# A change to a kernel

A Trainium2 kernel in raw Bass. Each change is traced through the code before it is run; then its result is given, and at the end why.

## The inputs

From the reference program:

~~~python
D_MODEL = 1024
BATCH = 1
SEQ = 1024
DEPTH = 1
DEC_BATCH = 8
DEC_SEQ = 4
PAST_LEN = 1024
PAGE_SIZE = 128
HEAD_DIM = 128
HEADS_PER_GROUP = 4
GROUP_WINDOWS = (128, 512, 2048)
GROUP_DILATIONS = (1, 4, 16)
N_GROUPS = 3
N_HEADS_A = N_GROUPS * HEADS_PER_GROUP
ATT_WIDTH = N_HEADS_A * HEAD_DIM
MERGE_WIDTH = HEADS_PER_GROUP * HEAD_DIM
ATT_SCALE = HEAD_DIM ** -0.5
LRU_WIDTH = D_MODEL
LRU_BLOCKS = 16
LRU_BLOCK = LRU_WIDTH // LRU_BLOCKS
CONV_WIDTH = 4
RG_C = 8.0
D_FF = 4 * D_MODEL
PLE_DIM = 256
REL_BUCKETS = 32
REL_MAX_DIST = 2048
NORM_EPS = 1e-6
NEG_INF = -1e30
SPLITS = (ATT_WIDTH, 2 * ATT_WIDTH, 3 * ATT_WIDTH, 3 * ATT_WIDTH + LRU_WIDTH,
          3 * ATT_WIDTH + 2 * LRU_WIDTH, 3 * ATT_WIDTH + 2 * LRU_WIDTH + D_MODEL)
IN_WIDTH = 3 * ATT_WIDTH + 2 * LRU_WIDTH + 2 * D_MODEL
kernel_name = 'dilated_swa_rglru_hybrid_step'
~~~

The reference program's inputs, by name, type and shape:

~~~text
x_prompt: float32 [1, 1024, 1024]
x_sample: float32 [8, 4, 1024]
p_prompt: float32 [1, 1, 1024, 256]
p_sample: float32 [1, 8, 4, 256]
cache_kv1: float32 [1, 8, 128, 2, 4, 128]
cache_kv2: float32 [1, 8, 512, 2, 4, 128]
cache_kv3: float32 [1, 8, 1024, 2, 4, 128]
state_conv: float32 [1, 8, 3, 1024]
state_lru: float32 [1, 8, 1024]
rel_bias: float32 [32, 12]
g_mix: float32 [1, 1024]
w_in: float32 [1, 1024, 8704]
g_q: float32 [1, 128]
g_k: float32 [1, 128]
w_oa: float32 [1, 512, 1024]
w_conv: float32 [1, 4, 1024]
b_conv: float32 [1, 1024]
w_rg_a: float32 [1, 16, 64, 64]
b_rg_a: float32 [1, 1024]
w_rg_i: float32 [1, 16, 64, 64]
b_rg_i: float32 [1, 1024]
lam: float32 [1, 1024]
w_ob: float32 [1, 1024, 1024]
w_o: float32 [1, 1024, 1024]
g_mlp: float32 [1, 1024]
w_up: float32 [1, 1024, 4096]
w_down: float32 [1, 4096, 1024]
g_ple: float32 [1, 1024]
w_ple_gate: float32 [1, 1024, 1024]
w_ple_in: float32 [1, 256, 1024]
~~~

## The kernel

This version passes the check below. Parts that the changes do not touch are left out, as marked.

~~~python
import math
from contextlib import ExitStack
import numpy as np
import concourse.bass as bass
from concourse import mybir
ALU = mybir.AluOpType
ACT = mybir.ActivationFunctionType
F32 = mybir.dt.float32
F32R = mybir.dt.float32r
AX_X = mybir.AxisListType.X
P = 128
D = 1024
KD = D // P
NP_ = 1024
DB, DS = 8, 4
NS = DB * DS
T = NP_ + NS
NCH = 3
CH = T // NCH
HD = 128
HG = 4
NG = 3
# ... lines 23 to 58 left out
def bias_selection():
    sel = np.zeros((BUCKETS + 1, NG, TB), np.float32)
    for g, dil in enumerate(DIL):
        def fill(at, slot):
            if slot is None:
# ... lines 64 to 84 left out
def build(nc, a):
    with ExitStack() as ctx:
        cursor = [16512]
        def alloc(name, shape, dt=F32):
            size = 4 * int(np.prod(shape[1:]))
# ... lines 90 to 126 left out
        for n in ("sel_loaded p_loaded wp_loaded vec_loaded const ident_done relb_done bias_psum bias_copied bias_stored table_stored "
                  "p_hi p_lo wp_hi wp_lo pin pev pe0_stored pe1_stored lam_a lam_v sq_x sum_x tot_x ln_x rs_x h h_hi h_lo").split():
            shared["S"][n] = sem("p_" + n)
# ... lines 130 to 160 left out
def prologue(nc, ctx, a, shared):
# ... lines 162 to 168 left out
    S = shared["S"]
# ... lines 170 to 191 left out
    def c3(ap):
        return ap.rearrange("p (c t) -> p c t", c=NCH)
# ... lines 194 to 241 left out
    def scalar(act):
        def square(k):
# ... lines 244 to 246 left out
            act.activation(sq[:, k % 2], X[:, k], ACT.Square).then_inc(S["sq_x"], 1)
# ... lines 248 to 255 left out
        def inverse_root(c):
            act.wait_ge(S["ln_x"], c + 1)
            act.activation(rstd[:, part(c)], rstd[:, part(c)], ACT.Exp, scale=-0.5).then_inc(S["rs_x"], 1)
# ... lines 259 to 301 left out
        for x in range(n, NCH * KD):
            split_h(*divmod(x, KD))
    def vector(dve):
        def add_square(k):
            dve.wait_ge(S["sq_x"], k + 1)
            if k == 1:
                dve.tensor_tensor(ssum[:], sq[:, 0], sq[:, 1], ALU.add).then_inc(S["sum_x"], 2)
            else:
                dve.wait_ge(S["sum_x"], k)
                dve.tensor_tensor(ssum[:], ssum[:], sq[:, k % 2], ALU.add).then_inc(S["sum_x"], 1)
        def scale_h(c, k):
            dve.wait_ge(S["rs_x"], c + 1)
            dve.scalar_tensor_tensor(out=X[:, k, part(c)], in0=X[:, k, part(c)], scalar=vcol("g_mix", k), in1=rstd[:, part(c)],
                                     op0=ALU.mult, op1=ALU.mult).then_inc(S["h"], 1)
# ... lines 316 to 323 left out
        def split(name, dst, src, hi, k):
            dve.wait_ge(S[name + "_hi"], k + 1)
            dve.tensor_tensor(dst[:, k], src[:, k], hi[:, k].bitcast(F32), ALU.subtract).then_inc(S[name + "_lo"], 1)
# ... lines 327 to 338 left out
        for c in range(NCH):
# ... lines 340 to 344 left out
    def tensor(pe):
        def embed(m):
# ... lines 347 to 354 left out
            for k in range(PKD):
                for w, x in ((wp_hi, p_lo), (wp_hi, p_hi), (wp_lo, p_hi)):
                    for c in range(NCH):
                        ins = pe.matmul(ps[s][:, c, 0:CH], w[:, k, m * P:(m + 1) * P], x[:, k, c * CH:(c + 1) * CH],
                                        start=k == 0 and x is p_lo, stop=k == PKD - 1 and w is wp_lo)
# ... lines 360 to 383 left out
        pe.wait_ge(S["ln_x"], NCH)
    return dict(sync=sync, gpsimd=gpsimd, scalar=scalar, vector=vector, tensor=tensor)
def attention(nc, ctx, a, shared):
# ... lines 387 to 409 left out
    vc_at = (0, 8 * T, 4 * KD * T - 4 * CSLOT[2] * HD)
    vc = [nc.alloc_sbuf_tensor_at(f"vcache{g}", [P, CSLOT[g], HD], F32, offset=shared["x_at"] + vc_at[g]) for g in range(NG)]
    assert 4 * CSLOT[0] * HD <= vc_at[1] and vc_at[1] + 4 * CSLOT[1] * HD <= vc_at[2]
    bias = alloc("bias", [P, 2 * P])
    bias_s = alloc("bias_s", [NS, NS + P])
    bias_n = alloc("bias_n", [NS, DS])
    same_seq = alloc("same_seq", [NS, NS])
    lt_s = alloc("lt_s", [P, NS])
    L = alloc("L", [P, 2, 2, 2 * P])
    pt = alloc("pt", [P, 4, P])
    vals = alloc("vals", [P, NS])
    mix = alloc("mix", [P, NG, SLOTS])
    mix_one = alloc("mix_one", [P, SLOTS])
    nmax = alloc("nmax", [P, 2])
    rsum = alloc("rsum", [P, 2])
    m_all = alloc("m_all", [P, NG * SLOTS])
    s_all = alloc("s_all", [P, NG * SLOTS])
    lse = alloc("lse", [P, NG * SLOTS])
    lse_row = alloc("lse_row", [NG * SLOTS, P])
    o_at = shared["cursor"][0]
    o0 = [alloc(f"o0_{n}", [P, T]) for n in range(2)]
    o1, o2 = alloc("o1", [P, T]), alloc("o2", [P, T])
    e_at = shared["cursor"][0]
    e = alloc("e_bc", [P, NG, T])
    alloc("probs_end", [P, NS * P - NG * T])
    probs = nc.alloc_sbuf_tensor_at("probs_bc", [P, NS, P], F32, offset=e_at)
    assert shared["cursor"][0] - e_at >= 4 * NS * P
    assert shared["cursor"][0] <= 229344, shared["cursor"][0]
    att_hi = nc.alloc_sbuf_tensor_at("att_hi", [P, HG, T], F32R, offset=hi_at)
    att_raw = nc.alloc_sbuf_tensor_at("att_raw", [P, HG, T], F32, offset=lo_at)
    att_lo = nc.alloc_sbuf_tensor_at("att_lo", [P, HG, T], F32R, offset=lo_at)
    shared.update(att_hi=att_hi, att_lo=att_lo, lo_at=lo_at, hi_at=hi_at, o_at=o_at, e_at=e_at, gqk=gqk, same_seq=same_seq,
                  m_all=m_all, s_all=s_all, L=L)
    assert hi_at - lo_at >= 4 * HG * T
    S = shared["S"]
    for n in ("w0_loaded w1_loaded whi wlo bias_loaded kc0_loaded kc1_loaded vc_loaded k_stored v_stored lse_stored e_loaded "
              "att_stored att_loaded att_hi att_lo once init2 initp proj sq_done ssum ln_done rs_done normed ones_done sq_hi_done sq_lo_done v_out vt_psum vt_done ga_out "
              "s_psum newb max_done nmax_done exp_done rcp_done p_norm pt_psum pt_ready o_psum o_ready new_used lt_ready "
              "kc_used lns lse_done lse_psum lse_copied mix_loaded mix_max sub ex mix_sum rec mixed mix_stored prod comb_a "
              "comb").split():
        S[n] = sem("at_" + n)
    earlier = {"probs_stored": ("once", 32), "probs_loaded": ("wp_lo", PKD), "vals_prod": ("p_hi", PKD), "vals_sum": ("wp_hi", PKD),
               "vals_done": ("sq_x", KD)}
    S.update({n: S[old] for n, (old, count) in earlier.items()})
    def since(name, n):
        return S[name], earlier[name][1] + n
    def wait(eng, name, n):
        if n > 0:
            eng.wait_ge(*since(name, n)) if name in earlier else eng.wait_ge(S[name], n)
    def turn(s):
        return 2 * (s // NG) + s % NG - 1
    def o_of(j, g):
        return (o0[j % 2], o1, o2)[g]
    def rows(i):
        return P if i < TL else NS
    def in_token_order(t, g):
        return t[:, 0:NP_] if g == 0 else t[:, 0:NP_].rearrange("p (r m) -> p m r", r=STRIDE[g])
    def in_group_order(t, g):
        return t[:, 0:NP_] if g == 0 else t[:, 0:NP_].rearrange("p (m r) -> p r m", r=STRIDE[g])
    def shaped(t, g, order):
        if g == 0:
            return t[:, 0:NP_]
        return t[:, 0:NP_].rearrange("p (m r) -> p m r", r=STRIDE[g]) if order == "token" else \
            t[:, 0:NP_].rearrange("p (r m) -> p r m", r=STRIDE[g])
    def chunk_places(dst, src, g, c):
        if g == 0:
            return [(dst[:, c * CH:(c + 1) * CH], slice(0, CH))]
        R, n = STRIDE[g], min(NP_ - c * CH, CH)
        at = c * CH // R
        out = [(dst[:, 0:NP_].rearrange("p (r m) -> p m r", r=R)[:, at:at + n // R], slice(0, n))]
        if c == NCH - 1:
            out.append((dst[:, NP_:T], slice(n, CH)))
        return out
    def as_placed(src, at, g):
        s = src[:, at]
        return s if g == 0 or at.stop - at.start == NS else s.rearrange("p (m r) -> p m r", r=STRIDE[g])
    A_K = (1, 2, 1)
    def upto(per_group, s):
        return sum(per_group) * (s // NG) + sum(per_group[:s % NG])
    def keys(g, u):
        prev = (g == 0 and u > 0) or (g == 1 and u % 2 == 1)
        return (u - 1, 2) if prev else (u, 1)
    def pair_units(p):
        return (2 * p, 2 * p + 1) if p < PAIRS - 1 else (TL,)
# ... lines 494 to 506 left out
    def lagged(cur, nxt, i, lag):
        return before(nxt if nxt is not None else cur + 1, i, lag)
    pj = [shared["ps"][0][:, c] for c in range(NCH)]
    pN, pS, pPT = (shared["ps"][1][:, c] for c in range(NCH))
    pO, pX = (shared["pair"][:, c] for c in range(2))
    pLT, pSS, pLSE = pX[:, 0:NS], pX[0:NS, P:2 * P + NS], pX[0:NG * SLOTS, 384:512]
    def sync(sp):
# ... lines 514 to 532 left out
        def load_cache(s, i):
# ... lines 534 to 538 left out
            if i == 3:
                if s < NG:
                    sp.wait_ge(S["h_hi"], NCH * KD)
                    sp.wait_ge(S["h_lo"], NCH * KD)
                if g:
                    wait(sp, "vals_done", max(turn(s) - 1, 0))
# ... lines 545 to 582 left out
        def store_mix(jj):
            sp.wait_ge(S["mixed"], jj + 1)
            wait(sp, "e_loaded", 16 * NG * jj)
# ... lines 586 to 588 left out
        def load_weights(jj):
            sp.wait_ge(S["mix_stored"], 32 * (jj + 1))
            sp.wait_ge(*since("vals_done", 2 * (jj + 1)))
            for g in range(NG):
                sp.dma_start(e[:, g], bass.AP(mix_dram.tensor, mix_dram.offset + g * T, [[0, P], [1, T]])).then_inc(S["e_loaded"], 16)
# ... lines 594 to 597 left out
        def load_probs(s):
            wait(sp, "probs_stored", 16 * (turn(s) + 1))
            wait(sp, "comb", s // NG)
            wait(sp, "vals_done", turn(s))
            sp.dma_start(probs[:].rearrange("p s k -> p (s k)"),
                         bass.AP(probs_dram.tensor, probs_dram.offset, [[0, P], [1, NS * P]])).then_inc(S["probs_loaded"], 16)
        def body(cur, nxt, i):
            if i % 3 == 0:
                load_w(3 * nxt + i // 3 + 2)
            if cur is not None:
                j, g = divmod(cur, NG)
                if 0 < cur <= NSTEP and g != 1 and i == 0:
                    load_probs(cur - 1)
                if cur < NSTEP and g and i == SLOTS - 1:
                    store_probs(cur)
                if cur == NSTEP and i == 2:
                    reload_heads()
                if i == 0 and cur < NSTEP:
                    store_kv(cur, 1)
                    load_bias(cur)
                if g == 0 and j:
                    if i == 1:
                        store_lse(j - 1)
                    elif i == 3:
                        load_mix(j - 1)
                    elif i == 8:
                        store_mix(j - 1)
                if i == 6 and g == 1 and 0 < j < HG:
                    wait(sp, "comb", j)
                    sp.dma_start(att_dram[j], o0[(j - 1) % 2][:]).then_inc(S["att_stored"], 16)
                if cur < NSTEP and i < 4:
                    load_cache(cur, i)
                if i == 1 and g == 1 and j:
                    load_weights(j - 1)
            if nxt < NSTEP and i == SLOTS - 1:
                store_kv(nxt, 0)
        def reload_heads():
            wait(sp, "o_psum", PAIRS * NSTEP)
            wait(sp, "v_stored", 16 * upto(A_K, NSTEP))
            wait(sp, "att_stored", 16 * (HG - 1))
            for j in range(HG - 1):
                sp.dma_start(att_raw[:, j], att_dram[j + 1]).then_inc(S["att_loaded"], 16)
        walk(body)
        wait(sp, "k_stored", 16 * upto(A_K, NSTEP))
        wait(sp, "v_stored", 16 * upto(A_K, NSTEP))
    def gpsimd(pool):
        def split_lo(b):
# ... lines 645 to 653 stand in the diff
            act.wait_ge(S[f"w{b % 2}_loaded"], 16 * (b // 2 + 1))
            wait(act, "proj", 3 * (b - 1))
            nk = KD if b < NQ else HG
            act.activation(w_hi[:, b % 2, 0:nk], w_raw[:, b % 2, 0:nk], ACT.Copy).then_inc(S["whi"], 1)
        def square(s, i):
            n = 6 * s + i
            act.wait_ge(S["proj"], SLOTS * s + i + 1)
            wait(act, "ssum", n - 1)
            act.activation(sq[:, n % 2], pj[i % 3][:, 0:CH], ACT.Square).then_inc(S["sq_done"], 1)
            wait(act, "normed", n - 1)
            act.wait_ge(S["sq_done"], n + 1)
            act.activation(sq_hi[:, n % 2], sq[:, n % 2], ACT.Copy).then_inc(S["sq_hi_done"], 1)
        def inverse_rms(s, i):
            n = 6 * s + i
            act.wait_ge(S["ssum"], n + 1)
            inv = rs[:, n % 2]
            act.activation(inv, pN[:, 0:CH], ACT.Ln, bias=c_eps[:], scale=1.0 / HD).then_inc(S["ln_done"], 1)
            act.wait_ge(S["ln_done"], n + 1)
            act.activation(inv, inv, ACT.Exp, scale=-0.5).then_inc(S["rs_done"], 1)
        def copy_v(s, i):
            c = i - 6
            act.wait_ge(S["proj"], SLOTS * s + i + 1)
            if c == 0:
                wait(act, "vt_psum", 3 * s)
                wait(act, "v_stored", 16 * upto(A_K, s))
            for dst, at in chunk_places(vT, pj[i % 3], s % NG, c):
                ins = act.activation(dst, as_placed(pj[i % 3], at, s % NG), ACT.Copy)
            ins.then_inc(S["v_out"], 1)
        def exps(s, p):
            g = s % NG
            act.wait_ge(S["nmax_done"], PAIRS * s + p + 1)
            for x, u in enumerate(pair_units(p)):
                r = rows(u)
                n = keys(g, u)[1] * P if u < TL else NS + CK[g]
                l = L[0:r, p % 2, x, 0:n]
                col = g * SLOTS + u
                ins = act.activation(l, l, ACT.Exp, bias=nmax[0:r, x:x + 1], accum_out=s_all[0:r, col:col + 1])
            ins.then_inc(S["exp_done"], 1)
        def copy_pt(s, p):
# ... lines 693 to 711 left out
        def body(cur, nxt, i):
            core = cur is not None and cur < NSTEP
# ... lines 714 to 716 left out
            if lag is not None:
# ... lines 718 to 724 left out
            if lag is not None and lag[0] < NSTEP and lag[1] < 6:
# ... lines 726 to 728 left out
            if cur is not None:
# ... lines 730 to 742 left out
        def copy_gate(s, i):
            m, c = divmod(SLOTS * (s - NSTEP) + i, NCH)
            act.wait_ge(S["proj"], SLOTS * s + i + 1)
            act.wait_ge(S["o_psum"], PAIRS * (NSTEP - 2))
            if m >= 2:
                act.wait_ge(*since("vals_done", 2 * HG if m >= 6 else 2 * HG - 1))
            act.activation(X[:, m, c * CH:(c + 1) * CH], pj[i % 3][:, 0:CH], ACT.Copy).then_inc(S["ga_out"], 1)
        def split_head(j):
# ... lines 751 to 755 left out
            else:
                wait(act, "comb", HG)
            src = att_raw[:, j] if j < HG - 1 else o0[j % 2][:]
# ... lines 759 to 763 left out
    def vector(dve):
# ... lines 765 to 770 left out
        def decay(part):
            y, z, z2, acc = lt[:, 1], lt[:, 2], lt[:, 3], lt[:, 4]
            if part == 0:
                dve.wait_ge(S["lam_a"], 2)
                chain(dve.tensor_scalar(z2, y, 2.0, None, ALU.add))
                chain(dve.reciprocal(acc, z2))
                chain(dve.tensor_tensor(z, y, acc, ALU.mult))
                chain(dve.tensor_tensor(z2, z, z, ALU.mult))
                chain(dve.tensor_scalar(acc, z2, 1.0 / 17, 1.0 / 15, ALU.mult, ALU.add))
            elif part < 4:
                for odd in ((13, 11), (9, 7, 5), (3, 1))[part - 1]:
                    chain(dve.tensor_tensor(acc, acc, z2, ALU.mult))
                    chain(dve.tensor_scalar(acc, acc, 1.0 / odd, None, ALU.add))
            else:
                chain(dve.tensor_tensor(acc, acc, z, ALU.mult))
                chain(dve.tensor_scalar(lt[:, 5], vec[:, VEC["lam"]:VEC["lam"] + KD], 0.0, 8.0, ALU.min, ALU.mult))
                chain(dve.tensor_scalar(acc, acc, -16.0, None, ALU.mult))
                chain(dve.tensor_tensor(clam[:], lt[:, 5], acc, ALU.add))
# ... lines 789 to 792 left out
        def normalise(s, i):
            j, g = divmod(s, NG)
            kind, c = divmod(i, NCH)
# ... lines 796 to 803 left out
            if i == NCH:
                wait(dve, "k_stored", 16 * upto(A_K, max(s - 1, 0)))
            for dst, at in chunk_places(qkt[s % 2][:, kind], None, g, c):
                ins = dve.scalar_tensor_tensor(out=dst, in0=as_placed(pj[i % 3], at, g), scalar=gqk[:, kind:kind + 1],
                                               in1=as_placed(rs[:, n % 2], at, g), op0=ALU.mult, op1=ALU.mult)
# ... lines 809 to 821 left out
        def scale_probs(s, p):
# ... lines 823 to 829 left out
            for x, u in enumerate(us):
                nk = keys(g, u)[1] * P if u < TL else NS + CK[g]
                l = L[0:r, p % 2, x, 0:nk]
                ins = dve.tensor_scalar(l, l, rsum[0:r, x:x + 1], None, ALU.mult)
            ins.then_inc(S["p_norm"], 1)
        def maxima(s, p):
            g = s % NG
            n = PAIRS * s + p
            us = pair_units(p)
            if p == 0:
                wait(dve, "bias_loaded", 16 * 3 * (s + 1))
                new = bias_s[:, 0:NS].rearrange("p (b t) -> p b t", t=DS)
                dve.tensor_tensor(new, bias_n[:].unsqueeze(1).to_broadcast([NS, DB, DS]),
                                  same_seq[:].rearrange("p (b t) -> p b t", t=DS), ALU.add).then_inc(S["newb"], 1)
                dve.wait_ge(S["newb"], s + 1)
            dve.wait_ge(S["s_psum"], n + 1)
            wait(dve, "pt_psum", PAIRS * s if p == 0 else n - 1)
            if p == 0 and s and g != 1:
                wait(dve, "probs_stored", 16 * (turn(s - 1) + 1))
            wait(dve, "exp_done", n)
            dve.memset(nmax[:], 0.0)
            for x, u in enumerate(us):
                r, nb = rows(u), keys(g, u)[1]
                if u == TL:
                    nk = NS + CK[g]
                    src, b = pSS[:, 0:nk], bias_s[:, 0:nk]
                else:
                    nk = nb * P
                    src = pS[:, x * 256:x * 256 + nk]
                    b = bias[:, 2 * P - nk:2 * P]
                col = g * SLOTS + u
                ins = dve.tensor_tensor_reduce(L[0:r, p % 2, x, 0:nk], src, b, 1.0, -3.0e38, ALU.add, ALU.max,
                                               m_all[0:r, col:col + 1])
            ins.then_inc(S["max_done"], 1)
            dve.wait_ge(S["max_done"], n + 1)
            r, col = rows(us[0]), g * SLOTS + us[0]
            dve.tensor_scalar(nmax[0:r, 0:len(us)], m_all[0:r, col:col + len(us)], -1.0, None, ALU.mult).then_inc(S["nmax_done"], 1)
        def copy_out(s, p):
            j, g = divmod(s, NG)
# ... lines 869 to 874 stand in the diff
            j, g = divmod(s, NG)
            n = turn(s)
            at = slice(q * NS // 4, (q + 1) * NS // 4)
            cols = NS // CSLOT[g]
            if q == 0:
                dve.wait_ge(*since("probs_loaded", 16 * (n + 1)))
                dve.wait_ge(S["vc_loaded"], 16 * (s + 1))
                wait(dve, "vals_done", n)
            p = probs[:, at].rearrange("p (c x) k -> p c x k", x=cols)
            c = vc[g][:, q * CSLOT[g] // 4:(q + 1) * CSLOT[g] // 4].unsqueeze(2).to_broadcast([P, CSLOT[g] // 4, cols, P])
            dve.tensor_tensor(p, p, c, ALU.mult).then_inc(S["vals_prod"], 1)
            dve.wait_ge(*since("vals_prod", 4 * n + q + 1))
            dve.reduce_sum(vals[:, at], probs[:, at], AX_X).then_inc(S["vals_sum"], 1)
            if q == 3:
                dve.wait_ge(*since("vals_sum", 4 * (n + 1)))
                dve.wait_ge(S["o_ready"], PAIRS * (s + 1))
                o = o_of(j, g)
                dve.tensor_tensor(o[:, NP_:T], o[:, NP_:T], vals[:], ALU.add).then_inc(S["vals_done"], 1)
        def lse_rows(jj):
            dve.wait_ge(S["lns"], jj + 1)
            dve.tensor_tensor(lse[:], lse[:], m_all[:], ALU.add).then_inc(S["lse_done"], 1)
            dve.wait_ge(S["lse_psum"], jj + 1)
            wait(dve, "lse_stored", 16 * jj)
            dve.tensor_copy(lse_row[:], pLSE).then_inc(S["lse_copied"], 1)
        def over_groups(op, jj, done):
            dve.tensor_tensor(mix_one[:], mix[:, 0], mix[:, 1], op).then_inc(S[done], 1)
            dve.wait_ge(S[done], 2 * jj + 1)
            dve.tensor_tensor(mix_one[:], mix_one[:], mix[:, 2], op).then_inc(S[done], 1)
            dve.wait_ge(S[done], 2 * jj + 2)
        def one():
            return mix_one[:].unsqueeze(1).to_broadcast([P, NG, SLOTS])
        def less_max(jj):
            dve.wait_ge(S["mix_loaded"], 16 * (NG + 1) * (jj + 1))
            over_groups(ALU.max, jj, "mix_max")
            dve.tensor_tensor(mix[:], mix[:], one(), ALU.subtract).then_inc(S["sub"], 1)
        def divide(jj):
            dve.wait_ge(S["ex"], jj + 1)
            over_groups(ALU.add, jj, "mix_sum")
            dve.reciprocal(mix_one[:], mix_one[:]).then_inc(S["rec"], 1)
            dve.wait_ge(S["rec"], jj + 1)
            dve.tensor_tensor(mix[:], mix[:], one(), ALU.mult).then_inc(S["mixed"], 1)
        def weigh(jj, g):
            dve.wait_ge(S["e_loaded"], 16 * NG * (jj + 1))
            if g:
                dve.wait_ge(*since("vals_done", 2 * jj + g))
            dst = o_of(jj, g)
            if g == 0:
                dve.tensor_tensor(dst[:], dst[:], e[:, g], ALU.mult).then_inc(S["prod"], 1)
            else:
                dve.tensor_tensor(shaped(dst, g, "group"), shaped(dst, g, "group"), in_group_order(e[:, g], g), ALU.mult)
                dve.tensor_tensor(dst[:, NP_:T], dst[:, NP_:T], e[:, g, NP_:T], ALU.mult).then_inc(S["prod"], 1)
        def combine(jj, part):
            if part == 0:
                dve.wait_ge(S["prod"], 3 * jj + 2)
            else:
                dve.wait_ge(S["prod"], 3 * (jj + 1))
                dve.wait_ge(S["comb_a"], jj + 1)
            g, done = ((1, "comb_a"), (2, "comb"))[part]
            dst, og = o0[jj % 2], o_of(jj, g)
            dve.tensor_tensor(shaped(dst, g, "token"), shaped(dst, g, "token"), in_token_order(og, g), ALU.add)
            dve.tensor_tensor(dst[:, NP_:T], dst[:, NP_:T], og[:, NP_:T], ALU.add).then_inc(S[done], 1)
        def split_head(j):
            dve.wait_ge(S["att_hi"], j + 1)
            if j == HG - 1:
                wait(dve, "o_psum", PAIRS * NSTEP)
            src = att_raw[:, j] if j < HG - 1 else o0[j % 2][:]
            dve.tensor_tensor(att_lo[:, j], src, att_hi[:, j].bitcast(F32), ALU.subtract).then_inc(S["att_lo"], 1)
        def body(cur, nxt, i):
            core = cur is not None and cur < NSTEP
            if core and 0 <= i - 3 < PAIRS:
                scale_probs(cur, i - 3)
            lag = lagged(cur, nxt, i, 1)
            if lag is not None and lag[0] < NSTEP and lag[1] < 6:
                square_rest(*lag)
            lag = lagged(cur, nxt, i, 2)
            if lag is not None and lag[0] < NSTEP and lag[1] < 6:
                normalise(*lag)
            if cur is None and i >= 4:
                decay(i - 4)
            if core and i < 3:
                copy_values(cur, i)
            if cur is not None:
                if core and 0 <= i - 2 < PAIRS:
                    maxima(cur, i - 2)
                if core and 0 <= i - 4 < PAIRS - 1:
                    copy_out(cur, i - 4)
                if 1 <= cur <= NSTEP and i == 3:
                    copy_out(cur - 1, PAIRS - 1)
                if 0 < cur <= NSTEP and cur % NG != 1 and 4 <= i < 8:
                    cached_values(cur - 1, i - 4)
                if cur == NSTEP and i in (5, 6, 7):
                    split_head(i - 5)
                j, g = divmod(cur, NG)
                if g == 0 and j and i == 1:
                    lse_rows(j - 1)
                if g == 0 and j:
                    if i == 5:
                        less_max(j - 1)
                    elif i == 7:
                        divide(j - 1)
                if g == 1 and j:
                    if i == 3:
# ... lines 977 to 985 stand in the diff
        dve.memset(mix[:], 0.0).then_inc(S["init2"], 1)
        dve.wait_ge(S["init2"], 2)
        dve.tensor_copy(ones_r[:], ones[:]).then_inc(S["ones_done"], 1)
        walk(body)
        split_head(HG - 1)
    def tensor(pe):
        pe.wait_ge(S["initp"], 3)
        def project(s, i, between):
            b, c = 3 * s + i // 3, i % 3
            if c == 0:
                pe.wait_ge(S["wlo"], b + 1)
            if s >= NSTEP:
                n = SLOTS * (s - NSTEP) + i
                if n < 3:
                    wait(pe, "v_out", 3 * (s - 1) + i + 1)
                else:
                    wait(pe, "ga_out", n - 2)
            elif i < 3:
                wait(pe, "v_out", 3 * (s - 1) + i + 1)
            else:
                wait(pe, "normed", 6 * s + i - 3 + 1)
            for k in range(KD):
                if k == 2 and between is not None and between[0] < NSTEP and between[1] < 6:
                    square_sums(*between)
                if s == 0 and i < 3:
                    pe.wait_ge(S["h_lo"], KD * c + k + 1)
                for w, x in ((w_hi, act_lo), (w_hi, act_hi), (w_lo, act_hi)):
                    ins = pe.matmul(pj[c][:, 0:CH], w[:, b % 2, k], x[:, k, c * CH:(c + 1) * CH],
                                    start=k == 0 and x is act_lo, stop=k == KD - 1 and w is w_lo)
            ins.then_inc(S["proj"], 1)
        def square_sums(s, i):
            n = 6 * s + i
            if n == 0:
                pe.wait_ge(S["ones_done"], 1)
            pe.wait_ge(S["sq_hi_done"], n + 1)
            pe.wait_ge(S["sq_lo_done"], n + 1)
            wait(pe, "ln_done", n)
            pe.matmul(pN[:, 0:CH], ones_r[:], sq_lo[:, n % 2], start=True, stop=False)
# ... lines 1024 to 1111 left out
        def body(cur, nxt, i):
            core = cur is not None and cur < NSTEP
# ... lines 1114 to 1116 left out
            if cur is not None:
# ... lines 1118 to 1187 left out
        self.slot, self.before, count = {}, {}, [0, 0]
# ... lines 1189 to 1201 left out
def dense(nc, ctx, a, shared):
# ... lines 1203 to 1210 left out
    G = [alloc(f"tmp{n}", [P, T]) for n in range(4)]
# ... lines 1212 to 1216 left out
    def region(at, end):
        place = [at]
        def sub(name, shape, dt=F32):
            t = nc.alloc_sbuf_tensor_at(name, shape, dt, offset=place[0])
            place[0] += (4 * int(np.prod(shape[1:])) + 31) // 32 * 32
# ... lines 1222 to 1251 left out
    ol = {o: placed(f"op{o}_lo", lo_at[o], [P, 4, TH], F32R) for o in range(7)}
    ot = {o: placed(f"op{o}_raw", lo_at[o], [P, 4, TH]) for o in (4, 5)}
    stage = [placed(f"hid_stage{y}", at, [P, 8, TH]) for y, at in
             enumerate((spare_at, shared["x_at"], shared["x_at"] + 4 * tile))]
    hraw = placed("hid_raw", spare_at, [P, 4, T])
    ring_at = shared["x_at"] + KD * tile
    up_raw = [placed(f"up_raw{y}", at, [P, 4, 4, P]) for y, at in enumerate((ring_at, g_at))]
    dn_raw = [placed(f"dn_raw{y}", at, [P, 4, 2, P]) for y, at in enumerate((ring_at + 4096, g_at))]
    up_sum = placed("up_sum", g_at + 2 * tile, [P, 2, 4, P])
    dn_sum = placed("dn_sum", g_at + 2 * tile, [P, 2, 2, P])
    up_hi, up_lo = (placed(n, ring_at + at, [P, 4, 4, P], F32R) for n, at in (("up_hi", 8192), ("up_lo", 16384)))
    dn_hi, dn_lo = (placed(n, ring_at + at, [P, 8, 2, P], F32R) for n, at in (("dn_hi", 8192), ("dn_lo", 16384)))
    gt_hi = placed("gt_hi", g_at + 3 * tile, [P, KD, P], F32R)
    gt_lo = placed("gt_lo", g_at + 4096, [P, KD, P], F32R)
    h3_hi = [placed(f"h3_hi{k}", (hi_at[k] if k < 6 else (spare_at, hi_at[6])[k - 6]), [P, T], F32R) for k in range(KD)]
    h3_lo = [placed(f"h3_lo{k}", (lo_at[k] if k < 6 else (spare_at + tile, lo_at[6])[k - 6]), [P, T], F32R) for k in range(KD)]
    sq_last = placed("sq_last", spare_at + 2 * tile, [P, T])
    ssq3 = placed("ssq3", spare_at + 3 * tile, [P, T])
    pe_out = [placed(f"pe_out{k}", (hi_at[k] if k < 7 else lo_at[0]) + tile, [P, T]) for k in range(KD)]
    gate = [placed(f"gate{y}", lo_at[1 + y] + tile, [P, T]) for y in range(2)]
    sq3_at = (spare_at + 2 * tile, spare_at, spare_at + tile, hi_at[6], spare_at + 2 * tile, lo_at[1] + tile, lo_at[2] + tile)
    sq3 = [ssq3] + [placed(f"sq3_{k + 1}", at, [P, T]) for k, at in enumerate(sq3_at)]
    rstd3 = placed("rstd3", lo_at[3] + tile, [P, T])
    psum, x2_dram, hid_dram = shared["psum"], shared["x2_dram"], shared["hid_dram"]
    U = Units()
    R = shared["R"]
    NB = NQ + len(R.sources)
    at, slot, before, block, done = R.at, R.slot, R.before, R.block, R.done
    S = shared["S"]
    for n in ("x0_loaded x1_loaded g_loaded "
              "prm_loaded "
              "tile0_loaded tile1_loaded tile2_loaded tile3_loaded tile4_loaded tile5_loaded tile6_loaded tile7_loaded "
              "y_stored st0_stored st1_stored "
              "mm ev0 ev1 ev_a sig_s init sga "
              "ghi glo cv rows xc_hi xc_lo la ex_a th asq qd root_b ix bd h0m h0a h0z scan z save "
              "z_hi z_lo u u_hi u_lo "
              "sqr ssq b_hi b_lo tot tot_s ln rstd "
              "op_hi op_lo whi_p wlo_p strip "
              "gl sg gp y").split():
        S[n] = sem("d_" + n)
    again = {
        "stage0": ("p_loaded", 32), "stage1": ("wp_loaded", 32), "stage2": ("sel_loaded", 32), "stage0b": ("table_stored", 192), "stage1b": ("pe0_stored", 64),
        "stage2b": ("pe1_stored", 64), "x2_added": ("prod", 12), "hraw0": ("kc0_loaded", 384),
        "hraw1": ("kc1_loaded", 384), "hraw2": ("bias_loaded", 576), "hraw3": ("vec_loaded", 16), "raw0a": ("e_loaded", 192),
        "raw0b": ("vc_loaded", 192), "raw1a": ("lse_stored", 64), "raw1b": ("att_stored", 48), "x2_0": ("bias_stored", 48),
        "x2_1": ("att_loaded", 48), "sq_h": ("sq_done", 72), "e1": ("exp_done", 60), "e6": ("pt_ready", 60),
        "e7": ("v_out", 36), "e3": ("rs_done", 72), "hx": ("lns", 4), "hid_hi": ("ln_done", 72),
        "e2": ("max_done", 60), "e5": ("normed", 72), "e4": ("o_ready", 60), "relu": ("p_norm", 60),
        "tsum": ("rcp_done", 60), "hid_lo": ("nmax_done", 60), "op_raw": ("vt_done", 36), "wsum": ("newb", 12),
    }
    S.update({n: S[old] for n, (old, count) in again.items()})
    def since(name, n):
        return S[name], again[name][1] + n if name in again else n
    def wait(eng, name, n):
        if n > 0:
            eng.wait_ge(S[name], n)
    def wait_evicted(eng, name, m):
        p = (name, m)
        eng.wait_ge(S[f"ev{slot[p]}"], before[p] + 1)
    def evict(ins, name, m):
        ins.then_inc(S[f"ev{slot[name, m]}"], 1)
    ps, pair, att_hi, att_lo = shared["ps"], shared["pair"], shared["att_hi"], shared["att_lo"]
    def out3(name, m):
        return ps[slot[name, m]][:, :, 0:CH]
    def c3(ap):
        return ap.rearrange("p (c t) -> p c t", c=NCH)
    def c2(ap):
        return ap.rearrange("p (c t) -> p c t", c=2)
    def seq(ap):
        return ap.rearrange("p (b t) -> p b t", b=DB)
    def hidden(m):
        return gate[m % 2]
    def weights(b):
        if b == block["gt", 0]:
            return gt_hi, gt_lo
        return w_hi[:, b % 2], w_lo[:, b % 2]
    def chain(r, m):
        at = {2: 6, 7: 0, 4: 0}.get(m, 4 - 2 * (r % 2))
        return psum[:, at:at + 2, 0:QT]
    def raw(r):
        return up_raw[r % 2] if r < NPAIR else dn_raw[r % 2]
    def sums(r):
        return up_sum if r < NPAIR else dn_sum
    def piece(n):
        r, m = U.order[n]
# ... lines 1337 to 1360 left out
    def sync(sp):
# ... lines 1362 to 1421 left out
        def load_x2(k):
            sp.wait_ge(*since(f"x2_{k % 2}", 16 * (KD // 2)))
            if k:
                sp.wait_ge(*since("x2_added", k))
# ... lines 1426 to 1478 left out
        for c in range(NCH):
# ... lines 1480 to 1482 left out
        wait(sp, "y_stored", 16 * (KD - 1 + NCH))
# ... lines 1484 to 1487 left out
    def tensor(pe):
        def product(name, m, hi, lo, ready=None, aside=False):
# ... lines 1490 to 1504 left out
            for k in range(nk):
# ... lines 1506 to 1509 left out
                if ready is not None:
                    pe.wait_ge(S[ready], k + 1)
                for w, x in ((whi, lo), (whi, hi), (wlo, hi)):
                    for c in range(NCH):
                        part = slice(c * CH, (c + 1) * CH)
                        at = x[k][:, part] if name == "gt" else x[:, k, part]
                        ins = pe.matmul(ps[s][:, c, 0:CH], w[:, k], at, start=k == 0 and x is lo, stop=k == nk - 1 and w is wlo)
# ... lines 1517 to 1531 left out
        def strip(r, m):
# ... lines 1533 to 1556 left out
            for k in range(nk):
# ... lines 1558 to 1560 left out
                for w, x in ((whi, ol[o]), (whi, oh[o]), (wlo, oh[o])):
                    for q in range(2):
                        ins = pe.matmul(out[:, q], w[:, k], x[:, at + k, q * QT:(q + 1) * QT],
                                        start=m in (1, 2, 7) and k == 0 and x is ol[o], stop=k == nk - 1 and w is wlo,
# ... lines 1565 to 1571 left out
        def gate_a(m):
# ... lines 1573 to 1575 left out
            for w, x in ((g_hi, xc_lo), (g_hi, xc_hi), (g_lo, xc_hi)):
                for c in range(2):
                    ins = pe.matmul(pair[:, c], w[:, 0], x[:, c * 512:(c + 1) * 512], start=x is xc_lo, stop=w is g_lo)
            ins.then_inc(S["mm"], 1)
        def gate_i(m):
            s = slot["ri", m]
            wait(pe, f"ev{s}", before["ri", m])
            for w, x in ((g_hi, xc_lo), (g_hi, xc_hi), (g_lo, xc_hi)):
                pe.matmul(ps[s][:, 0, CH:CH + NS], w[:, 0], x[:, NP_:T], start=x is xc_lo, stop=w is g_lo)
            for w, x in ((g_hi, xc_lo), (g_hi, xc_hi), (g_lo, xc_hi)):
                for c in range(NCH):
                    ins = pe.matmul(ps[s][:, c, 0:CH], w[:, 1], x[:, c * CH:(c + 1) * CH], start=x is xc_lo, stop=w is g_lo)
# ... lines 1588 to 1605 left out
    def scalar(act):
# ... lines 1607 to 1695 left out
        def squared(m):
# ... lines 1697 to 1699 left out
            dst = G[0] if m < KD - 1 else sq_last
            act.activation(dst[:], G[2 + m % 2][:], ACT.Square).then_inc(S["sqr"], 1)
# ... lines 1702 to 1745 left out
        def gate_hi(r, x):
# ... lines 1747 to 1749 left out
            act.wait_ge(*since("x2_added", KD))
# ... lines 1751 to 1826 left out
        for name, m in R.order:
# ... lines 1828 to 1885 left out
            elif name == "gt":
# ... lines 1887 to 1893 left out
                else:
                    for c in range(NCH):
# ... lines 1896 to 1898 left out
    def gpsimd(pool):
# ... lines 1900 to 1904 left out
        def add_squares(m):
# ... lines 1906 to 1909 left out
            else:
                pool.tensor_tensor(G[1][:], G[1][:], G[0][:] if m < KD - 1 else sq_last[:], ALU.add).then_inc(S["ssq"], 1)
        def add_gate_squares(m):
            pool.wait_ge(S["sqr"], KD + m + 1)
            pool.wait_ge(S["ssq"], KD + m - 1)
            pool.tensor_tensor(ssq3[:], ssq3[:], sq3[m][:], ALU.add).then_inc(S["ssq"], 1)
# ... lines 1916 to 1919 left out
        def weight_sums(r):
# ... lines 1921 to 1925 left out
            pool.tensor_tensor(W[:, 0], A[:, 2], A[:, 3], ALU.add).then_inc(S["wsum"], 1)
# ... lines 1927 to 1972 left out
    def vector(dve):
        def gate_lo(r, x):
# ... lines 1975 to 1978 left out
            dve.scalar_tensor_tensor(out=h3_lo[m][:], in0=X[:, m], scalar=vcol("g_ple", m), in1=h3_hi[m][:].bitcast(F32),
                                     op0=ALU.mult, op1=ALU.subtract).then_inc(S["b_lo"], 1)
        def add_gate_squares(m):
            dve.wait_ge(S["sqr"], KD + m + 1)
            dve.wait_ge(S["ssq"], KD + m - 1)
            dve.tensor_tensor(ssq3[:], ssq3[:], sq3[m][:], ALU.add).then_inc(S["ssq"], 1)
        def add_x2(k, r):
# ... lines 1986 to 1992 left out
            dve.tensor_tensor(X[:, k], X[:, k], hraw[:, 3], ALU.add).then_inc(S["x2_added"], 1)
# ... lines 1994 to 2015 left out
        def weight_sums(r):
# ... lines 2017 to 2026 left out
            dve.tensor_tensor(W[:, 0], A[:, 2], A[:, 3], ALU.add).then_inc(S["wsum"], 1)
# ... lines 2028 to 2035 left out
        def add_chain(r, m):
            at, prior = {2: (1, 1), 5: (3, 7), 4: (2, 6)}[m]
            dst = c2(staged(r)[:, at])
            dve.wait_ge(*since(f"e{prior}", r + 1))
            dve.wait_ge(S["strip"], U.done(r, m))
            dve.tensor_tensor(dst, dst, chain(r, m), ALU.add).then_inc(S[f"e{m}"], 1)
        def add_residual(r, m):
# ... lines 2043 to 2048 left out
            if added:
                dve.wait_ge(*since("x2_added", added))
            dst = c2(residual(r, m))
            dve.wait_ge(S["strip"], U.done(r, m))
            dve.tensor_tensor(dst, dst, chain(r, m), ALU.add).then_inc(S[f"e{m}"], 1)
        def relu_hidden(r):
# ... lines 2055 to 2057 left out
            dve.scalar_tensor_tensor(out=h[:, 1], in0=h[:, 1], scalar=0.0, in1=G[3][:, 0:TH], op0=ALU.max, op1=ALU.mult).then_inc(S["relu"], 1)
            dve.wait_ge(*since("e3", r + 1))
            dve.scalar_tensor_tensor(out=h[:, 0], in0=h[:, 0], scalar=0.0, in1=G[3][:, TH:T], op0=ALU.max, op1=ALU.mult).then_inc(S["relu"], 1)
            dve.wait_ge(*since("e4", r + 1))
            dve.wait_ge(*since("e5", r + 1))
            dve.scalar_tensor_tensor(out=h[:, 2:4], in0=h[:, 2:4], scalar=0.0, in1=k2(G[3][:]), op0=ALU.max, op1=ALU.mult).then_inc(S["relu"], 1)
# ... lines 2064 to 2118 left out
        def finish(m):
# ... lines 2120 to 2122 left out
            dve.tensor_tensor(g[:], g[:], pe_out[m][:], ALU.mult).then_inc(S["gp"], 1)
            dve.wait_ge(S["gp"], m + 1)
            dve.tensor_tensor(X[:, m], X[:, m], g[:], ALU.add).then_inc(S["y"], 1)
        def finish_last(m):
            g = hidden(m)
            parts = [slice(c * CH, (c + 1) * CH) for c in range(NCH)]
            dve.wait_ge(S["mm"], done("gt", m))
            dve.wait_ge(S[f"tile{m}_loaded"], 48)
            for c in range(NCH):
                dve.tensor_tensor(g[:, parts[c]], ps[slot["gt", m]][:, c, 0:CH], rstd3[:, parts[c]], ALU.mult).then_inc(S["gl"], 1)
            for c in range(NCH):
                dve.wait_ge(S["sg"], m + c + 1)
                dve.tensor_tensor(g[:, parts[c]], g[:, parts[c]], pe_out[m][:, parts[c]], ALU.mult).then_inc(S["gp"], 1)
                dve.wait_ge(S["gp"], m + c + 1)
                dve.tensor_tensor(X[:, m, parts[c]], X[:, m, parts[c]], g[:, parts[c]], ALU.add).then_inc(S["y"], 1)
        def conv(m):
# ... lines 2139 to 2144 left out
            dve.tensor_scalar(xc[:, 0:NP_], xcat[:, 0:NP_], w[:, 0:1], b, ALU.mult, ALU.add)
            dve.tensor_scalar(seq(xc[:, NP_:T]), xcat_s[:, :, 0:DS], w[:, 0:1], b, ALU.mult, ALU.add).then_inc(S["cv"], 1)
            for j in range(1, 4):
                wait(dve, "cv", 4 * m + j)
                dve.scalar_tensor_tensor(out=xc[:, 0:NP_], in0=xcat[:, j:j + NP_], scalar=w[:, j:j + 1], in1=xc[:, 0:NP_],
                                         op0=ALU.mult, op1=ALU.add)
                dve.scalar_tensor_tensor(out=seq(xc[:, NP_:T]), in0=xcat_s[:, :, j:j + DS], scalar=w[:, j:j + 1],
                                         in1=seq(xc[:, NP_:T]), op0=ALU.mult, op1=ALU.add).then_inc(S["cv"], 1)
        def decay(m):
# ... lines 2154 to 2157 left out
            dve.tensor_scalar(lb[:], ra[:], clam[:, m:m + 1], None, ALU.mult).then_inc(S["la"], 1)
            wait_evicted(dve, "ri", m)
            dve.tensor_tensor(ri[:], ri[:], xc[:], ALU.mult).then_inc(S["ix"], 1)
            dve.wait_ge(S["ex_a"], m + 1)
            dve.tensor_tensor(ra[:], la[:], la[:], ALU.mult).then_inc(S["asq"], 1)
            dve.wait_ge(S["asq"], m + 1)
            dve.wait_ge(S["th"], m + 1)
            dve.scalar_tensor_tensor(out=ra[:], in0=ra[:], scalar=1.0, in1=lb[:], op0=ALU.add, op1=ALU.mult).then_inc(S["qd"], 1)
            first = seq(la[:, NP_:T])[:, :, 0]
            dve.tensor_tensor(tmp8[:], first, prm(m, 31, 39), ALU.mult).then_inc(S["h0m"], 1)
        def recur(m):
# ... lines 2169 to 2172 left out
            dve.tensor_tensor(lb[:], lb[:], ri[:], ALU.mult).then_inc(S["bd"], 1)
# ... lines 2174 to 2176 left out
            dve.tensor_tensor(b0, b0, tmp8[:], ALU.add).then_inc(S["h0a"], 1)
# ... lines 2178 to 2181 left out
            dve.tensor_tensor_scan(lh[:], la[:], lb[:], 0.0, ALU.mult, ALU.add).then_inc(S["scan"], 1)
            dve.wait_ge(S["scan"], m + 1)
            wait_evicted(dve, "yb", m)
            dve.tensor_tensor(Z[:, m], lh[:], gel[y][:], ALU.mult).then_inc(S["z"], 1)
# ... lines 2186 to 2194 left out
        for name, m in R.order:
            if name == "ao":
                dve.wait_ge(S["sga"], m + 1)
                dve.wait_ge(S["mm"], done(name, m))
                evict(dve.tensor_tensor(c3(X[:, m]), c3(X[:, m]), out3(name, m), ALU.mult), name, m)
# ... lines 2200 to 2213 left out
            elif name == "bo":
# ... lines 2215 to 2217 left out
                ins = dve.tensor_tensor(c3(g[:]), c3(g[:]), out3(name, m), ALU.mult)
                evict(ins, name, m)
                wait_evicted(dve, name, m)
                dve.tensor_tensor(X[:, m], X[:, m], g[:], ALU.add).then_inc(S["u"], 1)
# ... lines 2222 to 2228 left out
            elif name == "wo":
# ... lines 2230 to 2235 left out
                evict(dve.tensor_tensor(c3(g[:]), c3(g[:]), out3(name, m), ALU.add), name, m)
# ... lines 2237 to 2242 left out
            elif name == "gt":
# ... lines 2244 to 2249 left out
                if m < KD - 1:
                    evict(dve.tensor_tensor(c3(g[:]), out3(name, m), c3(rstd3[:]), ALU.mult), name, m)
# ... lines 2252 to 2320 left out
~~~

## The check

Each version is built for the chip and then run in the instruction-level simulator with its race detector on. The run must end, and the outputs must be finite and agree with the reference within bounds. A version can fail by a data race, a semaphore race, a deadlock, NaN or inf, wrong values, a read of memory that it has not written, or a refusal by the build. The simulator fills memory that was never written with NaN and refuses most reads of bytes that still belong to an earlier tile. The race detector takes semaphore waits and drains, with what follows from them, as order. Queue order serves between TensorE's matmuls and transposes, except in the row-tile case below; on another engine it does not order a compute instruction's write after an earlier compute instruction's read, whatever the distance. It also counts as data races, when nothing orders them, two engines on one PSUM bank and 32-partition quadrant, reads included; two matmuls from different row tiles of one tiling mode into one bank and quadrant; and two Pool instructions in which different Q7 cores both read or both write the same 16 partitions, the cores being counted from each operand's start partition. A wait on an engine's compute instruction covers its earlier compute instructions. Most reads of SBUF or PSUM bytes last written under another tensor's name are refused, padding included.

## Change 1, to the kernel above

~~~diff
--- before.py
+++ after.py
@@ -645,9 +645,24 @@
             pool.wait_ge(S["whi"], b + 1)
             nk = KD if b < NQ else HG
             pool.tensor_tensor(w_lo[:, b % 2, 0:nk], w_raw[:, b % 2, 0:nk], w_hi[:, b % 2, 0:nk].bitcast(F32), ALU.subtract).then_inc(S["wlo"], 1)
+        def weigh_last(jj):
+            g, dst = 2, o_of(jj, 2)
+            pool.wait_ge(S["e_loaded"], 16 * NG * (jj + 1))
+            pool.wait_ge(*since("vals_done", 2 * jj + 2))
+            pool.tensor_tensor(shaped(dst, g, "group"), shaped(dst, g, "group"), in_group_order(e[:, g], g), ALU.mult)
+            pool.tensor_tensor(dst[:, NP_:T], dst[:, NP_:T], e[:, g, NP_:T], ALU.mult).then_inc(S["prod"], 1)
+        def add_last(jj):
+            g, dst, og = 2, o0[jj % 2], o_of(jj, 2)
+            pool.wait_ge(S["prod"], 3 * (jj + 1))
+            pool.wait_ge(S["comb_a"], jj + 1)
+            pool.tensor_tensor(shaped(dst, g, "token"), shaped(dst, g, "token"), in_token_order(og, g), ALU.add)
+            pool.tensor_tensor(dst[:, NP_:T], dst[:, NP_:T], og[:, NP_:T], ALU.add).then_inc(S["comb"], 1)
         def body(cur, nxt, i):
             if i % 3 == 0:
                 split_lo(3 * nxt + i // 3 + 1)
+            if cur is not None and cur % NG == 1 and cur > NG and i == 4:
+                weigh_last(cur // NG - 1)
+                add_last(cur // NG - 1)
         walk(body)
     def scalar(act):
         def split_hi(b):
@@ -869,6 +884,8 @@
             dve.wait_ge(S["o_psum"], PAIRS * s + p + 1)
             if p == 0 and g == 0:
                 wait(dve, "att_stored", 16 * (j - 1))
+            if p == 0 and g == 2:
+                wait(dve, "comb", j)
             w = 2 * P if p < PAIRS - 1 else NS
             dve.tensor_copy(o_of(j, g)[:, p * 2 * P:p * 2 * P + w], pO[:, 0:w]).then_inc(S["o_ready"], 1)
         def cached_values(s, q):
@@ -977,9 +994,6 @@
                         weigh(j - 1, 0)
                         weigh(j - 1, 1)
                         combine(j - 1, 0)
-                    elif i == 4:
-                        weigh(j - 1, 2)
-                        combine(j - 1, 1)
         dve.wait_ge(S["initp"], 3)
         wait(dve, "once", 16 * 2)
         dve.tensor_scalar(gqk[:, 0:1], gqk[:, 0:1], SCALE, None, ALU.mult).then_inc(S["init2"], 1)
~~~

### Trace

**Step 1. The hunks.**
- Hunk 1 adds `weigh_last(jj)` and `add_last(jj)` to `gpsimd`. They touch o2, `e[:, 2]`, `o0[jj % 2]` and the semaphores `e_loaded`, `vals_done`, `prod`, `comb_a` and `comb`. They are called at `cur % NG == 1`, `cur > NG`, `i == 4`, so at cur = 4, 7, 10, 13, with jj = 0, 1, 2, 3.
- Hunk 2 adds `wait(dve, "comb", j)` to `copy_out` at p = 0, g = 2.
- Hunk 3 removes `weigh(j - 1, 2)` and `combine(j - 1, 1)` from the VectorE body at i = 4. With them go the VectorE waits on `vals_done` 2jj+2, `prod` 3(jj+1) and `comb_a` jj+1.

**Step 2. Pool operands.**
Both inputs and the output of each new `tensor_tensor` are SBUF float32 tiles: o0 and o2 are `[P, T]`, and e is `[P, NG, T]`. No PSUM is involved, so the GpSimd ban on PSUM does not bite. For g = 2, `shaped(dst, 2, "group")` is "p (r m) -> p r m" and `in_group_order(e[:, 2], 2)` is "p (m r) -> p r m", so the two shapes agree as `[128, R, 1024/R]`. In the addition, "p (m r) -> p r m" for o0 meets... `shaped(..., "token")` gives "(m r) -> p r m", while `in_token_order(og, 2)` gives "(r m) -> p m r".

Read literally, these differ in dimension order, unless the two expressions are checked again against the code. `shaped` returns "(m r) -> p r m" when `order == "token"`, shape `[128, R, M]`, and "(r m) -> p r m" otherwise, also `[128, R, M]`. `in_token_order` gives `[128, M, R]`. With STRIDE[2] unseen, R = 16 would give M = 64 and the dims would disagree. But the removed call `combine(jj, 1)` used exactly these expressions with g = 2, and the values it produced were accepted. The change of engine does not alter the shapes, and STRIDE is left out; if M equals R (32 by 32), the two are the same shape. That would hold for STRIDE[2] = 32, but STRIDE is not printed. The operands are unchanged from an expression that built and gave right values, so no new fault is attributed here.

All operands start at partition 0, so Q7 core k keeps to partitions 16k to 16k+15 in every instruction.

**Step 3. The counts of `prod`.**
Does one head still raise `prod` by three? VectorE `weigh(jj, 0)` adds 1, `weigh(jj, 1)` adds 1, and Pool `weigh_last` adds 1. After four heads the count is 12, which matches `"x2_added": ("prod", 12)`. The total is right. The incrementers are now two engines, so the intermediate values need a look.

**Step 4. The wait at `3 * jj + 2`.**
VectorE at cur = 4, i = 3, jj = 0 issues:
- `weigh(0, 0)`, after `e_loaded >= 48`; it raises `prod`.
- `weigh(0, 1)`, after `vals_done` 1; two multiplications on o1, the second raising `prod`.
- `combine(0, 0)`, which has `dve.wait_ge(S["prod"], 3 * jj + 2)`, so 2, and then adds o1 into o0.

Pool at cur = 4, i = 4 issues `weigh_last(0)`: `e_loaded >= 48`, `vals_done` 2, two multiplications, `prod` + 1.

Does anything make Pool's increment come after VectorE's two? `weigh_last` waits on neither `prod` nor `comb_a` before its multiplications; those waits stand only in `add_last`, after the increment. `load_weights(0)` already has `sp.wait_ge(*since("vals_done", 2 * (jj + 1)))` before the e loads, so `vals_done` 2 holds by the time `e_loaded` is 48. Both engines are therefore released by the same DMA event.

Earlier Pool work is `split_lo(3*5 + 1 + 1)` = `split_lo(17)` at i = 3, which waits on ScalarE's `whi`. The printed waits of `split_hi` are the weight load and `proj`, and neither names `prod` or `comb_a`. VectorE's results at i = 3 feed no such chain in the printed lines.

So the value 2 can be reached as weigh 0 + weigh 1, or as weigh 0 + Pool's weigh 2. In the second case the wait passes while `weigh(0, 1)` is still in flight. The Trainium skill's page on VectorE states that its per-op DRAIN does not make a same-engine read after write safe, so program order on VectorE does not rescue it. `combine(0, 0)` would then read o1 before the products of `weigh(0, 1)` are ordered with it.

For jj = 1 the wait is 5, from a base of 3 that is settled: `comb` 1 precedes the `mix` work for the next head through `copy_out`'s new wait. The same pair is open again. For jj = 3 the wait is 11 from base 9, the same once more. Every head has the ambiguity.

**Step 5. `add_last`'s waits.**
`prod >= 3 * (jj + 1)` needs all three increments, so it is unambiguous, and `comb_a >= jj + 1` comes from VectorE alone. Pool's o2 products carry Pool's own `prod`, so its read of o2 is covered, as is o0 by `comb_a`.

**Step 6. Reuse of o2, o0, o1 and e.**
- o2 is next written by `copy_out` at s = 3j+2, p = 0. The new `wait(dve, "comb", j)` closes that for jj = j-1.
- o1 is next written by `copy_out` at g = 1, i = 4. `maxima(cur, 2)` precedes it in the same body and waits on its own `max_done`, which was issued after `combine` at i = 3, so the earlier read is covered.
- e is overwritten by `load_probs`, which waits on `comb` s // NG. Pool had `comb_a` before its `comb`, so the VectorE reads of `e[:, 0]` and `e[:, 1]` precede too.
- o0 is stored only after `comb`, by `wait(sp, "comb", j)`.

**Step 7. Deadlock.**
Pool blocked at cur = 4, i = 4 holds back `split_lo(18)` and later ones. It waits on `e_loaded`, `vals_done` and VectorE's i = 3 work. These depend on `mix_stored` and cached values of the previous head, and block 17 has already been split. No cycle appears in the printed lines.

**Step 8. Weighing.**
The fault met first is the `prod` wait in `combine(jj, 0)` at jj = 0, where increments from VectorE and Pool are unordered and either set can satisfy 2. The ambiguity exists by construction, whatever the timing. The data race on o1 follows from it, so it ranks second. The forecast is a semaphore race on `prod`.

Verdict before the run: it fails with a semaphore race (chance of passing: 6 in 100).

### Result

The version failed with a semaphore race.

~~~text
SemaphoreRace: DVE (I-7467) waits for semaphore $187 at_prod >= 2, which can be met by Pool (I-1667) (incremented it to 1), DVE (I-7461) (incremented it to 2) and also by DVE (I-7461) (incremented it to 2), DVE (I-7465) (incremented it to 3): on hardware the wait may pass after either.
~~~

## Trying a fix

Step 4 found this fault. DVE I-7467 is the wait of `combine(0, 0)` on `at_prod` 2; Pool I-1667 is `weigh_last(0)`, and DVE I-7461 and I-7465 are `weigh(0, 0)` and `weigh(0, 1)`. Pool's raise must follow that wait, which `comb_a` at jj + 1 proves.

~~~diff
--- before.py
+++ after.py
@@ -651,4 +651,5 @@
             pool.wait_ge(*since("vals_done", 2 * jj + 2))
             pool.tensor_tensor(shaped(dst, g, "group"), shaped(dst, g, "group"), in_group_order(e[:, g], g), ALU.mult)
+            pool.wait_ge(S["comb_a"], jj + 1)
             pool.tensor_tensor(dst[:, NP_:T], dst[:, NP_:T], e[:, g, NP_:T], ALU.mult).then_inc(S["prod"], 1)
         def add_last(jj):
~~~

VectorE raises `comb_a` only after its wait for `prod` 3jj + 2, so Pool's raise now follows that wait. The next head's raises follow `comb`, through `copy_out`. The total stays 12 for `x2_added`. No cycle is added, since `add_last` already needed `comb_a`, and VectorE's wait for `prod` 3jj + 2 is met by its own two raises on top of the earlier heads' 3jj, without Pool's raise of this head. The remaining risk is a left-out reader or a later writer of the o or e space that had relied on VectorE's order; that is the smaller weight. Chance of passing: 82 in 100.

The patched version passed the check.

The run confirms that the wait cures the race; the patched version was not run on a chip. The cause's "Pool's raise must follow that wait" is too strong: it would also serve to order Pool's raise after both VectorE raises that the wait counts, as by a Pool wait on `prod` 3jj + 2 before that raise, or to give Pool a separate semaphore, with `prod` recounted. The patch gives up the overlap of Pool's last o2 multiplication with `combine(jj, 0)`, and keeps that of the first. The `comb_a` wait in `add_last` is now redundant.

## Why change 1 failed

The message shows a wait that different sets of increments can reach. Pool's increment was ordered neither after the wait for `3 * jj + 2` nor after the two VectorE increments that the wait was meant to count. In the passing kernel all three increments of `prod` were VectorE's, and `weigh(j - 1, 2)` stood after `combine(j - 1, 0)`.

Harm on a chip is unclear. The Trainium skill's VectorE page says its DRAIN does not make a read after write safe, but that one intervening op removed the staleness it measured. One other op stands between each o1 multiply and the add that reads its columns.

The trace in hindsight. The forecast was right, and step 4 decided it. Its "program order on VectorE does not rescue it" goes too far for the chip, by the same page's words on an intervening op.

Step 2 misread the code: for order "token", `shaped` returns "p (m r) -> p m r", not "p r m", so its shape is that of `in_token_order`, "p (r m) -> p m r", whatever STRIDE[2] is. The doubt and the "32 by 32" guess had no ground. Steps 4 and 7 lean on the unseen `walk` for nxt = 5; with it, 3 × 5 + 1 + 1 = 17 holds.

The patched version keeps those expressions and passed. That also settles the deadlock doubt of step 7 and the reuse doubts of step 6 for the simulator. The o1 race of step 8 is absent there, since `3 * jj + 2` now covers both VectorE products of the head.

To carry over. When one of several increments of a counting semaphore moves to another engine, list for each intermediate wait every set of increments that can reach its value; order the moved one after that wait or after all the increments that the wait is meant to count, or give it its own semaphore and recount any later base built on the old total.
